# A change to a kernel

A Trainium2 kernel in Tile. Each change is traced through the code before it is run; then its result is given, and at the end why.

## The inputs

From the reference program:

~~~python
D_MODEL = 1024
BATCH = 1
SEQ = 256
DEPTH = 2
D_FF = 2816
DN_HEADS = 4
DN_HEAD_DIM = 128
DN_KEY_DIM = DN_HEADS * DN_HEAD_DIM
DN_VAL_DIM = DN_HEADS * DN_HEAD_DIM
DN_CONV = 4
DN_CHUNK = 64
CV_CHANNELS = 512
CV_KERNEL = 31
MLA_HEADS = 4
MLA_Q_LORA = 384
MLA_KV_LORA = 256
MLA_NOPE = 128
MLA_ROPE = 64
MLA_V = 128
ATTN_BLOCK = 128
ROPE_THETA = 10000.0
N_BRANCHES = 3
DEEPNORM_ALPHA = (2 * DEPTH) ** 0.25
DEEPNORM_BETA = (8 * DEPTH) ** -0.25
NORM_EPS = 1e-5
IN_SIZES = (DN_KEY_DIM, DN_KEY_DIM, DN_VAL_DIM, DN_VAL_DIM, DN_HEADS, DN_HEADS,
            2 * CV_CHANNELS, MLA_Q_LORA, MLA_KV_LORA, MLA_ROPE, N_BRANCHES * D_MODEL)
D_IN = sum(IN_SIZES)
DEPTH_2 = 1
D_MIX = D_MODEL
D_LRU = D_MIX // 2
D_ATTN = D_MIX - D_LRU
N_LRU_BLOCKS = 8
LRU_BLOCK = D_LRU // N_LRU_BLOCKS
CONV_WIDTH = 4
LRU_C = 8.0
N_HEADS = 8
HEAD_DIM = D_ATTN // N_HEADS
MOBA_BLOCK = 256
MOBA_TOPK = 3
Q_CHUNK = 32
REL_BUCKETS = 32
REL_MAX_DIST = 128
N_GROUPS = 4
EXPERTS_PER_GROUP = 8
def setup_inputs(seed=0):
    out = dict(first_inputs(seed))
    for name, value in second_inputs(seed + 1).items():
        if name != "x":
            out[name + "_2"] = value
    return out
def setup_inputs(seed=0):
    import zlib
    import numpy as np
    out = dict(_drawn_inputs(seed))
    spreads = {}
    factors = {'b_gate': 8.0,
     'dn_a_log': 3.704,
     'dn_norm_w': 27.286,
     'cv_glu_b': 8.0,
     'cv_dw_b': 8.0,
     'cv_ln_g': 8.0,
     'cv_ln_b': 8.0,
     'cv_b_pw2': 8.0,
     'mla_q_norm_w': 8.0,
     'mla_kv_norm_w': 8.0,
     'b_ada_2': 3.498,
     'conv_b_2': 6.182,
     'w_gate_a_2': 2.793,
     'b_gate_a_2': 55.992,
     'b_gate_x_2': 8.0,
     'norm_lru_g_2': 8.0,
     'norm_attn_g_2': 8.0,
     'ln1_b_2': 2.717,
     'b_router_group_2': 56.506,
     'b_router_expert_2': 54.953,
     'ln2_b_2': 2.76}
    for name, (base, spread) in spreads.items():
        noise = np.random.default_rng([zlib.crc32(name.encode()), seed]).standard_normal(out[name].shape)
        drawn = base * np.exp(spread * noise) if base else spread * noise
        out[name] = jnp.asarray(drawn.astype(out[name].dtype))
    for name, factor in factors.items():
        out[name] = (out[name] * factor).astype(out[name].dtype)
    return out
~~~

## The kernel

This version passes the check below. Parts that the changes do not touch are left out, as marked.

~~~python
import numpy as np
from contextlib import ExitStack
import concourse.bass as bass
import concourse.tile as tile
from concourse import mybir
F32 = mybir.dt.float32
F32R = mybir.dt.float32r
I32 = mybir.dt.int32
AF = mybir.ActivationFunctionType
OP = mybir.AluOpType
AX = mybir.AxisListType
PSUM = bass.MemoryType.PSUM
UNIT = 1024
# ... lines 14 to 18 left out
        self.units = []
# ... lines 20 to 29 left out
def rows(w, k):
# ... lines 31 to 40 left out
    tiles = [[rows(w, k)[:, c:c + 128] for k in range(nk)] for c in cols]
# ... lines 42 to 52 left out
    tiles = lambda c0, n: [c0 + 128 * i for i in range(n)]
# ... lines 54 to 79 left out
    ], axis=1)
# ... lines 81 to 99 left out
    before = np.zeros((128, 240))
# ... lines 101 to 109 left out
V_OWN, V_BEF, V_TAP, V_INV, N_CONV = 0, 240, 480, 720, 976
M_ID, M_UP, M_LOW, M_LEV, M_NEG, M_LEV_T, N_CONST = 0, 1, 2, 3, 10, 11, 12 * 128
# ... lines 112 to 125 left out
def moe_units(lay, p):
    router = np.concatenate([p["w_router_group_2"], p["w_router_expert_2"]], axis=1)
    lay.add([rows(router, k) for k in range(8)])
    for e in range(32):
        w1, w3, w2 = p["w1_2"][e], p["w3_2"][e], p["w2_2"][e]
# ... lines 131 to 141 left out
    ], axis=1)
# ... lines 143 to 155 left out
        self.tiles = tiles
# ... lines 157 to 162 left out
class K:
    def __init__(self, ctx, tc, ap):
        self.tc, self.nc, self.ap = tc, tc.nc, ap
        nc = self.nc
        P = lambda name, bufs, **k: ctx.enter_context(tc.tile_pool(name=name, bufs=bufs, **k))
        self.const = P("const", 1)
# ... lines 169 to 182 left out
        self.sums = P("sums", 4, space=PSUM)
# ... lines 184 to 189 left out
        self.cm = self.const.tile([128, N_CONST], F32, name="cm")
        nc.sync.dma_start(self.cm[:, :128], ap["consts"][:, :128])
        self.ident = self.mask(M_ID)
# ... lines 193 to 201 left out
    def later(self):
        ins = self.nc.sync.dma_start(self.cm[:, 128:], self.ap["consts"][:, 128:])
        self.after(ins, self.fetched)
        self.cv = self.const.tile([128, 1024], F32, name="cv", tag="cv", bufs=1)[:, :N_CONV]
# ... lines 206 to 209 left out
    def ta(self, name, dt=F32):
        return self.pa.tile([128, 512], dt, name=name, tag="pa")
    def t2(self, name, dt=F32):
        return self.pb.tile([128, 512], dt, name=name, tag="pb")
# ... lines 214 to 221 left out
    def unit(self, n=UNIT, where="w", gain=None, behind=None):
# ... lines 223 to 225 left out
        ins = nc.sync.dma_start(raw[:, :n], self.ap["wpk"][u][:, :n])
# ... lines 227 to 236 left out
        if where == "w":
            wh = self.wh_p.tile([128, UNIT], F32R, name="wh")
            wl = self.wl_p.tile([128, UNIT], F32R, name="wl")
        elif where == "g":
            w = self.gt.tile([128, 2, UNIT], F32R, name="wg", tag="gate")
            wh, wl = w[:, 0], w[:, 1]
        else:
            wh, wl = (self.bt.tile([128, UNIT], F32R, name=n, tag=n) for n in ("bh", "bl"))
        hi, lo = self.split(wh[:, :n], wl[:, :n], raw[:, :n], gain)
        last = self.hold.pop() if where == "w" and self.hold else None
        for ins, other in zip((hi, lo), last or ()):
            self.after(ins, other)
        return wh, wl
    def after(self, ins, other):
        self.tc.add_manual_dep(ins.ins, other.ins.name,
                               mybir.DependencyInfo(mybir.DependencyClass.NoSync, mybir.DependencyReason.DATA),
                               reason="order")
    def mm3(self, out, a, b, start, stop, skip=False):
        nc = self.nc
        (ah, al), (bh, bl) = a, b
        nc.tensor.matmul(out, ah, bh, start=start, stop=False, skip_group_check=skip)
        nc.tensor.matmul(out, ah, bl, start=False, stop=False, skip_group_check=skip)
        return nc.tensor.matmul(out, al, bh, start=False, stop=stop, skip_group_check=skip)
# ... lines 260 to 265 left out
    def warm(self, n, behind, *operands, tag="tr"):
        p = self.bank(tag)
        for _ in range(n):
            ins = self.nc.tensor.matmul(p, *operands, start=True, stop=True)
            self.after(ins, behind)
            behind = ins
# ... lines 272 to 276 left out
    def gen_a(self, xT, ncol, use, tag="gu", nk=8):
        xh, xl = xT
        nc = self.nc
        if nk == 8:
            for c in range(0, ncol, 2):
                s = self.ta("both").rearrange("p (j t) -> p j t", j=2)
                for j in range(2):
                    wh, wl = self.unit()
                    p = self.bank(tag)
                    for k in range(8):
                        ks = slice(128 * k, 128 * k + 128)
# ... lines 288 to 296 left out
        for c in range(0, ncol, 2):
            p = self.bank(tag).rearrange("p (j t) -> p j t", j=2)
            for j in range(2):
                if (c + j) % per == 0:
                    wh, wl = self.unit(min(per, ncol - c - j) * nk * 128)
# ... lines 302 to 309 left out
    def gen_b(self, xT, n, use, tag="gu", nk=8, where="w"):
        xh, xl = xT
        per = UNIT // n
        units = []
        for t in range(2):
            p = self.bank(tag)
            ts = slice(128 * t, 128 * t + 128)
            for k in range(nk):
                if t == 0 and k % per == 0:
                    units.append(self.unit(min(per, nk - k) * n, where[len(units) % len(where)]))
                wh, wl = units[k // per]
# ... lines 321 to 326 left out
    def residual(self, acc, xT, t):
        ts = slice(128 * t, 128 * t + 128)
# ... lines 329 to 333 left out
    def out_b(self, xT, acc, nk=8, pat="wwgwbwwg"):
        xh, xl = xT
        units = [self.unit(where=pat[k]) for k in range(nk)]
        for t in range(2):
            ts = slice(128 * t, 128 * t + 128)
            for k in range(nk):
                wh, wl = units[k]
# ... lines 341 to 344 left out
    def ffn(self, xT, coef, part, feed=None, rows=None):
        nc, nch = self.nc, 11
        xh, xl = xT
        acc = self.acc_banks()
        units = {}
# ... lines 350 to 358 left out
        def products(g, c, t, ds):
            for d in ds:
                wh, wl = units[c][d // 2]
                s = slice(512 * (d % 2), 512 * (d % 2) + 512)
                ts = slice(128 * t, 128 * t + 128)
                ins = self.mm3(g, (xh[:, d, ts], xl[:, d, ts]), (wh[:, s], wl[:, s]), d == 0, d == 7, bool(feed))
            return ins
        def gu(c, t, *prev):
# ... lines 367 to 389 left out
        def down(c, t):
            hh, hl = hid.pop((c, t))
            for half in range(2):
                for k in range(2):
                    wh, wl = units[c][4 + k]
                    s = slice(512 * half, 512 * half + 512)
                    ks = slice(128 * k, 128 * k + 128)
# ... lines 397 to 400 left out
        if feed:
# ... lines 402 to 407 left out
            gs = [self.bank("gu") for _ in range(2)]
# ... lines 409 to 449 left out
    def rsqrt(self, out, in_, add, mul=1.0):
        nc, n = self.nc, in_.shape[-1]
        v = self.sm(n, "rsv")
        nc.vector.tensor_scalar(v, in_, mul, add, op0=OP.mult, op1=OP.add)
# ... lines 454 to 460 left out
    def stats(self, src, eps, behind=None):
# ... lines 462 to 471 left out
    def norm_out(self, accs, eps, gb):
        nc = self.nc
        o = [self.gt.tile([128, 2, 1024], F32, name="o", tag="gate")[:, 0] for _ in range(2)]
        st, ins = [], None
        for acc in accs:
            mu, rs = self.stats(acc, eps, ins)
            shift = self.sm(1, "shift")
            ins = nc.vector.scalar_tensor_tensor(shift, mu, -1.0, rs, op0=OP.mult, op1=OP.mult)
            st.append((mu, rs, shift))
        for t, (acc, (mu, rs, shift), m) in enumerate(zip(accs, st, (512, 768))):
# ... lines 482 to 484 left out
            ins = nc.gpsimd.tensor_tensor(out=o[t][:, s], in0=o[t][:, s], in1=gb[1][:, s], op=OP.add)
# ... lines 486 to 493 left out
    def layer_norm(self, acc, eps, ln, row, xT, store=False):
# ... lines 495 to 497 left out
        for t in range(2):
            mu, rs = self.stats(acc[t], eps)
            for k in range(2):
# ... lines 501 to 504 left out
                trs, ends = self.transpose_split(n, xT, 4 * k, t)
# ... lines 506 to 516 left out
        for tr in self.turns:
            self.after(tr, ins)
        self.turns = []
    def transpose_split(self, src, xT, d0, t):
        p = self.bank("tr")
        trs = self.transposes(p, [src[:, 128 * j:128 * j + 128] for j in range(4)])
        ts = slice(128 * t, 128 * t + 128)
# ... lines 524 to 576 left out
        st.half = self.const.tile([128, 28], F32, name="half", tag="half", bufs=1)
# ... lines 578 to 591 left out
        acc = self.acc_banks()
# ... lines 593 to 607 left out
    def latents(self, st):
# ... lines 609 to 615 left out
        def use_c(t, p):
            ss = self.sm(3, "ss")
            jq = self.t2("jq")
# ... lines 619 to 622 left out
            s2 = self.sm(2, "s2")
# ... lines 624 to 634 left out
            ts = slice(128 * t, 128 * t + 128)
# ... lines 636 to 647 left out
    def qkv(self, st):
        nc = self.nc
        st.ch = {}
        C = lambda i: st.cols[:, i:i + 1]
# ... lines 652 to 668 left out
    def delta(self, st):
# ... lines 670 to 723 left out
        for t in range(2):
            ts = slice(128 * t, 128 * t + 128)
# ... lines 726 to 729 left out
            E, ET = self.ta("E"), self.ta("ET")
# ... lines 731 to 752 left out
            X, XT = self.ta("X"), self.ta("XT")
# ... lines 754 to 782 left out
            R = self.ta("R")
# ... lines 784 to 803 left out
            if t == 0:
# ... lines 805 to 810 left out
                for h in range(4):
                    nc.scalar.activation(kd[:, H[h]], pk[:, H[h]], AF.Copy, scale=ed[:, h:h + 1])
# ... lines 813 to 815 left out
                S = self.ta("S")
                nc.scalar.activation(S, pS, AF.Copy)
            else:
                pqs = self.bank("acc")
                for h in range(4):
                    nc.tensor.matmul(pqs[:, H[h]], ch["q", h][:, ts], S[:, H[h]], start=h == 0, stop=True, skip_group_check=True)
                for h in range(4):
                    nc.vector.scalar_tensor_tensor(o[:, H[h]], pqs[:, H[h]], c1(eg, h), o[:, H[h]], op0=OP.mult, op1=OP.add)
            st.o.append(o)
            yield
    def delta_out(self, st):
        nc = self.nc
        st.yT = self.new_bT()
        for t in range(2):
            o = st.o[t]
            ss = self.sm(4, "sso")
            jq = self.t2("jq")
            for h in range(4):
                hs = slice(128 * h, 128 * h + 128)
                nc.scalar.activation(jq[:, hs], o[:, hs], AF.Square, accum_out=ss[:, h:h + 1])
# ... lines 836 to 847 left out
    def others(self, st):
        nc, xT, row = self.nc, st.xT, st.row
        C = lambda i: st.cols[:, i:i + 1]
# ... lines 851 to 853 left out
        for m0, m1 in ((0, 128), (128, 240)):
            p = self.bank("tr")
            nc.tensor.matmul(p[:m1 - m0], self.cv[:31, V_TAP + m0:V_TAP + m1], tap[:31], start=True, stop=True)
            u = self.t2("U")
            nc.scalar.activation(u[:m1 - m0], p[:m1 - m0], AF.Copy)
            U.append(u)
        hc = [self.t2("hc") for _ in range(2)]
        def use_glu(c, p):
            i = c // 2
            sg = self.t1("sgl")
            nc.scalar.activation(sg, p[:, 1], AF.Tanh, scale=0.5, bias=st.half[:, i:i + 1])
# ... lines 865 to 869 left out
        def conv():
            ht, kk, ns = [], [], []
            for t in range(2):
                pt = self.bank("tr")
# ... lines 874 to 876 left out
                ht.append(h)
            yield
            def forward(t):
                for u, (m0, m1) in zip(U, ((0, 128), (128, 240))):
                    p = self.bank("tr")
                    n = m1 - m0
                    nc.tensor.matmul(p[:n], self.cv[:, V_OWN + m0:V_OWN + m1], ht[t], start=True, stop=t == 0)
                    if t:
                        nc.tensor.matmul(p[:n], self.cv[:, V_BEF + m0:V_BEF + m1], ht[0], start=False, stop=True)
# ... lines 886 to 889 left out
                    kk.append(q)
            def inverse(t):
                pt = self.bank("tr")
                nc.tensor.matmul(pt, self.cv[:, V_INV:V_INV + 128], kk[2 * t], start=True, stop=False)
                nc.tensor.matmul(pt, self.cv[:113, V_INV + 128:V_INV + 256], kk[2 * t + 1][:113], start=False, stop=True)
# ... lines 895 to 901 left out
                nc.vector.tensor_scalar(n, pt, mv[:, :1], rs, op0=OP.subtract, op1=OP.mult)
                ns.append(n)
            def turn(t):
                pt = self.bank("tr")
                self.transposes(pt, [ns[t][:, 128 * i:128 * i + 128] for i in range(4)])
                ts = slice(128 * t, 128 * t + 128)
                for i in range(4):
                    nc.scalar.activation(yc[i // 2].rearrange("p (j t) -> p j t", j=2)[:, i % 2, ts],
                                         pt[:, 128 * i:128 * i + 128], AF.Silu, scale=C(C_LNG + i), bias=C(C_LNB + i))
# ... lines 911 to 922 left out
        def gate(b):
            g = st.gate[b] = self.gt.tile([128, 8, 256], F32, name="gate", tag="gate")
            def f(c, p):
                for j in range(2):
                    i = 4 + 8 * b + c + j
                    nc.scalar.activation(g[:, c + j], p[:, j], AF.Tanh, scale=0.5, bias=st.half[:, i:i + 1])
# ... lines 929 to 936 left out
        def use_qr(t, p):
# ... lines 938 to 946 left out
            for dst, a, b, op in ((o5[:, :, :32], x1, x2, OP.subtract), (o5[:, :, 32:], x2, x1, OP.add)):
# ... lines 948 to 952 left out
            pt = self.bank("tr")
            self.transposes(pt, [ro[:, 128 * j:128 * j + 128] for j in range(4)])
            ts = slice(128 * t, 128 * t + 128)
            for j, dst in enumerate((qrT, krT)):
                nc.scalar.activation(dst.rearrange("p (j t) -> p j t", j=2)[:, :, ts],
                                     pt[:, 256 * j:256 * j + 256].rearrange("p (j t) -> p j t", j=2), AF.Copy)
        yield from self.gen_b(st.cq, 256, use_qr, nk=3)
# ... lines 960 to 965 left out
        yield from self.gen_a(st.cq, 4, keep(qn), nk=3)
        yield from self.gen_a(st.ckv, 4, keep(kn), nk=2)
        def use_v(t, p):
            v = self.t2("vv")
            nc.scalar.activation(v, p, AF.Copy)
            vv.append(v)
        yield from self.gen_b(st.ckv, 512, use_v, nk=2)
# ... lines 973 to 976 left out
        g2 = gate(2)
        oT = self.new_bT()
        yield from self.attention(st, qn, kn, vv, qrT, krT, oT, g2)
        yield from g2
# ... lines 981 to 983 left out
        yield from self.gen_a(oT, 8, first, nk=4)
# ... lines 985 to 990 left out
        yield from self.gen_a(ycT, 8, second, nk=4)
        st.z = []
        def use_z(t, p):
# ... lines 994 to 998 left out
            st.z.append(z)
        yield from self.gen_b(xT, 512, use_z)
        yield from gate(0)
    def attention(self, st, qn, kn, vv, qrT, krT, oT, between):
        nc = self.nc
        sc = 192.0 ** -0.5
        neg = self.mask(M_NEG)
        for i in range(2):
# ... lines 1007 to 1011 left out
            banks = [self.bank("tr") for _ in range(nk)]
            P = [self.t2("P") for _ in range(nk)]
            sv, pv = [], []
            for h in range(4):
                s = banks[h * nk // 4][:, (h * w) % 512:(h * w) % 512 + w]
                sv.append(s)
                pv.append(P[h * nk // 4][:, (h * w) % 512:(h * w) % 512 + w])
# ... lines 1019 to 1021 left out
            for b, bk in enumerate(banks):
                v = bk.rearrange("p (h k) -> p h k", h=n)
                nc.vector.tensor_add(v[:, :, w - 128:], v[:, :, w - 128:], neg[:, None, :].to_broadcast([128, n, 128]))
                nc.vector.tensor_reduce(m[:, n * b:n * b + n], v, axis=AX.X, op=OP.max)
            nc.vector.tensor_scalar_mul(nm, m, -sc)
            for h in range(4):
                nc.scalar.activation(pv[h], sv[h], AF.Exp, scale=sc, bias=nm[:, h:h + 1], accum_out=sums[:, h:h + 1])
# ... lines 1029 to 1034 left out
            for kt in range(nk):
                pp = self.bank("tr")
# ... lines 1037 to 1039 left out
                PT.append(t)
            po = self.bank("tr")
# ... lines 1042 to 1065 left out
    def ada(self, part):
        nc = self.nc
        if part == 0:
            self.mod2 = self.const.tile([128, 2, 48], F32, name="mod2")
        if part == 3:
            cols = self.cols2 = self.const.tile([128, N_COLS2], F32, name="cols2", tag="cols", bufs=1)
            nc.sync.dma_start(cols, self.ap["mix2cols"])
            self.lam = self.const.tile([128, 12], F32, name="lam")
# ... lines 1074 to 1078 left out
        c = [self.ta("c") for _ in range(2)]
# ... lines 1080 to 1082 left out
        for i in range(12):
            j = 12 * part + i
            for k in range(2):
                raw = self.ta("ada")
                nc.sync.dma_start(raw, self.ap["wada"][j][:, 512 * k:512 * k + 512])
                ins = nc.vector.scalar_tensor_tensor(raw, raw, 1.0, c[k], op0=OP.mult, op1=OP.mult,
                                                     accum_out=self.mod2[:, k, j:j + 1])
                self.after(ins, self.behind)
# ... lines 1091 to 1102 left out
    def mod_rows(self, js, g=None, behind=None):
        nc = self.nc
        if g is None:
            g = self.gt.tile([128, 8, 256], F32, name="mrow", tag="gate").rearrange("p a b -> p (a b)")
        out = []
        for n, j in enumerate(js):
            for half in range(2):
                p = self.bank("tr")
                for i in range(4):
                    col = self.mod[:, 8 * j + 4 * half + i:8 * j + 4 * half + i + 1]
                    ins = nc.tensor.matmul(p[:, 128 * i:128 * i + 128], col.to_broadcast([128, 128]), self.ident,
                                           start=True, stop=True)
                    if behind:
                        self.after(ins, behind)
                nc.scalar.activation(g[:, 1024 * n + 512 * half:1024 * n + 512 * half + 512], p, AF.Copy)
            out.append(g[:, 1024 * n:1024 * n + 1024])
        return out
    def norm_mod(self, src, eps, gb, h, js, xT, rows=None, ready=None):
        nc = self.nc
        sc, sh = (self.mod[:, 8 * j:8 * j + 8] for j in js)
        half = [slice(512 * k, 512 * k + 512) for k in range(2)]
        lows = []
        def back(t):
            ts = slice(128 * t, 128 * t + 128)
            for x, r in zip(xT, rows[t]):
# ... lines 1128 to 1138 stand in the diff
            s1, s2, w = self.sm(2, "s1"), self.sm(2, "s2"), self.sm(6, "w")
            for s, xk, k in zip(half, x, range(2)):
                n = self.t2("n")
                nc.vector.scalar_tensor_tensor(n, xk, mu, gb[0][:, s], op0=OP.subtract, op1=OP.mult)
                nc.vector.scalar_tensor_tensor(h[t][:, s], n, rs, gb[1][:, s], op0=OP.mult, op1=OP.add,
                                               accum_out=s1[:, k:k + 1])
# ... lines 1145 to 1182 stand in the diff
            if t and not rows:
# ... lines 1184 to 1189 stand in the diff
        cols = self.cols2
        C = lambda i: cols[:, i:i + 1]
        flat = lambda p: p.rearrange("p j t -> p (j t)")
        sp, hb = self.lam[:, :4], self.lam[:, 4:]
        vv = []
        def use_v(t, p):
            v = self.t2("vv")
            nc.scalar.activation(v, p, AF.Copy)
            vv.append(v)
        gv = self.gen_b(xT, 512, use_v, where="ppqq")
        self.warm(4, next(gv), self.ident, self.cm[:, :512])
# ... lines 1201 to 1203 left out
        g1, = self.mod_rows((2,))
        bias = self.gt.tile([128, 8, 2, 128], F32, name="bias", tag="gate")
        nc.sync.dma_start(bias.rearrange("p a b c -> p (a b c)"), self.ap["relbias"])
        nc.vector.tensor_add(bias[:, :, 1], bias[:, :, 1], self.mask(M_NEG)[:, None, :].to_broadcast([128, 8, 128]))
# ... lines 1208 to 1212 left out
        def use_k(c, p):
            for j in range(2):
                t = self.ta("kz")
# ... lines 1216 to 1221 left out
        def use_x(c, p):
# ... lines 1223 to 1230 left out
            xc.append(o)
        la, gi = [], []
        def gates():
# ... lines 1234 to 1236 left out
            wg = [self.ta("wg") for _ in range(2)]
            for k in range(2):
                nc.scalar.activation(wg[k], raw[:, 512 * k:512 * k + 512], AF.Copy)
            for c in range(0, 4, 2):
                yield
                for k, lst in enumerate((la, gi)):
                    p = self.bank("gu")
                    o = self.ta("rg")
                    for j in range(2):
# ... lines 1246 to 1248 left out
                        nc.scalar.activation(o[:, js], p[:, js], AF.Tanh, bias=hb[:, 4 * k + c + j:4 * k + c + j + 1], scale=0.5)
                        if k == 0:
                            nc.vector.tensor_scalar(o[:, js], o[:, js], 1.0, sp[:, c + j:c + j + 1], op0=OP.add, op1=OP.mult)
                    lst.append(o)
            yield
        hs = []
        def lru():
            aa2, ah = [], []
            for i in range(2):
                th, a2, a = self.ta("th"), self.ta("a2"), self.ta("a")
                nc.scalar.activation(th, la[i], AF.Tanh)
                nc.scalar.activation(a2, la[i], AF.Exp, scale=2.0)
# ... lines 1261 to 1264 left out
                aa2.append(a2)
                ah.append(a)
            for i in range(2):
                nc.scalar.activation(aa2[i], aa2[i], AF.Sqrt)
            for i in range(2):
                nc.vector.tensor_mul(gi[i], gi[i], aa2[i])
                hl = self.ta("hl")
# ... lines 1272 to 1274 left out
                hs.append(hl)
        mT, aT = self.new_bT(), self.new_bT()
        rs, ra = self.sm(2, "rs4"), self.sm(2, "ra")
        def attention(i):
# ... lines 1279 to 1284 left out
            for hg in range(2):
                Ps = [self.t2("P") for _ in range(nk)]
                for b in range(nk):
                    bk = self.bank("acc" if i else "tr")
# ... lines 1289 to 1293 left out
                    bsl = bias[:, h0:h0 + n, 2 - nk:].rearrange("p h b k -> p h (b k)")
                    nc.vector.scalar_tensor_tensor(v3(Ps[b]), v3(bk), 0.125, bsl, op0=OP.mult, op1=OP.add)
                    nc.vector.tensor_reduce(nm[:, h0:h0 + n], v3(Ps[b]), axis=AX.X, op=OP.max, negate=True)
                for m in range(4):
                    hh = 4 * hg + m
                    Ph = Ps[m * nk // 4][:, (m * w) % 512:(m * w) % 512 + w]
                    nc.scalar.activation(Ph, Ph, AF.Exp, bias=nm[:, hh:hh + 1], accum_out=sums[:, hh:hh + 1])
                    sv.append(Ph)
                yield
            for hg in range(2):
                for kt in range(nk):
                    pp = self.bank("tr")
# ... lines 1306 to 1308 left out
            po = self.bank("tr")
# ... lines 1310 to 1318 left out
            ss, jq = self.sm(1, "ssa"), self.t2("jq")
            nc.scalar.activation(jq, o, AF.Square, accum_out=ss)
# ... lines 1321 to 1324 left out
        def use_y(c, p):
            if c:
                ys.append(flat(p))
            else:
                g = self.t2("gel")
                nc.scalar.activation(g, flat(p), AF.Copy)
                ys.append(g)
        def joined():
            for i, src in enumerate(ys):
# ... lines 1334 to 1339 left out
                nc.scalar.activation(sq, hs[i], AF.Square)
                sqs.append(sq)
# ... lines 1342 to 1346 left out
        lru()
        next(y)
        joined()
        acc, units, part = {}, [self.unit(where=w, gain=C(D_NA + i)) for i, w in enumerate("wwww")], {}
        units += [self.unit(where=w, gain=C(D_NL + i)) for i, w in enumerate("wwpp")]
# ... lines 1352 to 1362 stand in the diff
            nc.vector.scalar_tensor_tensor(r, p, n[:, t:t + 1], g1[:, s], op0=OP.mult, op1=OP.mult)
            return r
        half = [slice(512 * k, 512 * k + 512) for k in range(2)]
        def attended(t):
            for k, p in enumerate(out(aT, t, range(4))):
# ... lines 1368 to 1371 left out
        pn = self.bank("gu")
        for t in range(2):
            for j in range(2):
                nc.tensor.matmul(pn[:, t:t + 1], sqs[0][:, 256 * j + 128 * t:256 * j + 128 * t + 128], self.ones,
                                 start=j == 0, stop=j == 1)
        self.rsqrt(rs, pn[:, :2], 1e-5, 1.0 / 512)
        acc[0] = out(mT, 0, range(4, 8))
        def res(t, q):
# ... lines 1380 to 1386 stand in the diff
        return res
    def cuts(self, tile):
        at = 0
        def cut(p, n):
            nonlocal at
# ... lines 1392 to 1394 left out
    def router(self, xT, late):
# ... lines 1396 to 1400 left out
        nc.vector.tensor_add(fold, self.ident[:72, :36], self.ident[:72, 36:72])
# ... lines 1402 to 1407 left out
        wide = lambda a, n: a.to_broadcast([128, 2, n])
# ... lines 1409 to 1411 left out
        wx = self.wh_p.tile([128, UNIT], F32R, name="wh")[:, :576].rearrange("p (k n) -> p k n", k=8)
        r3 = raw[:, :288].rearrange("p (k n) -> p k n", k=8)
        nc.scalar.activation(wx[:, :, :36], r3, AF.Copy)
        self.after(nc.vector.tensor_sub(wx[:, :, 36:], r3, wx[:, :, :36].bitcast(F32)), self.squares)
        p = self.bank("gu")[:72, :256]
# ... lines 1417 to 1419 left out
        lt = self.t1("lt")
        self.behind = nc.scalar.activation(lt[:72], p, AF.Identity, bias=rb[:72, :1])
        L = self.bank("gu")[:, :72].rearrange("p (t n) -> p t n", t=2)
        for t in range(2):
            self.logits = nc.tensor.matmul(L[:, t], lt[:72, 128 * t:128 * t + 128], fold, start=True, stop=True)
        groups = new(4)
# ... lines 1426 to 1432 stand in the diff
            m, hot, place = new(1), new(n), new(1)
            nc.vector.tensor_reduce(m, x, axis=AX.X, op=OP.max)
            nc.vector.tensor_tensor(out=hot, in0=x, in1=wide(m, n), op=OP.is_equal)
            nc.vector.tensor_tensor(out=hot, in0=hot, in1=down[:, :, :n], op=OP.mult)
            nc.vector.tensor_reduce(place, hot, axis=AX.X, op=OP.max)
            nc.vector.tensor_tensor(out=hot, in0=hot, in1=wide(place, n), op=OP.is_equal)
            return m, hot
        mg, hg = best(g4, 4)
        E = new(32)
# ... lines 1442 to 1444 left out
            nc.vector.tensor_tensor(out=E[:, t].rearrange("p (g e) -> p g e", g=4),
                                    in0=e32[:, t].rearrange("p (g e) -> p g e", g=4),
                                    in1=hg[:, t].unsqueeze(2).to_broadcast([128, 4, 8]), op=OP.add)
        m1, A = best(E, 32)
        nc.vector.scalar_tensor_tensor(E, A, 4.0 * NEG, E, op0=OP.mult, op1=OP.add)
# ... lines 1450 to 1461 stand in the diff
            nc.vector.tensor_tensor(out=H, in0=B, in1=wide(w2, 32), op=OP.mult)
            nc.vector.tensor_add(G, G, H)
            gx = mo.tile([128, 2, 64], F32R, name="gx")
            self.split(gx[:, :, :32], gx[:, :, 32:], G)
            return gx
        return A, B, weights
    def moe(self, xT, rows, late, h):
        nc, tc = self.nc, self.tc
        self.stage.close()
        mo = self.mo = self.stage.enter_context(tc.tile_pool(name="mo", bufs=1))
        pool_ps = self.psums
        pool_ps.close()
        self.ps = pool_ps.enter_context(tc.tile_pool(name="ps1", bufs=1, space=PSUM))
        acc = self.opened
# ... lines 1476 to 1481 left out
        cut = self.cuts(self.wl_p.tile([128, UNIT], F32R, name="wl"))
        before, ones, er, C, M, C2, act, before2, hot = (
            cut(p, n) for p, n in ((128, 128), (128, 128), (32, 32), (128, 66), (128, 128), (128, 128), (64, 4), (32, 64), (64, 136)))
# ... lines 1485 to 1489 left out
        nc.vector.memset(one_f, 1.0)
        for ins in (nc.vector.tensor_sub(before, self.mask(M_UP), self.ident),
                    nc.vector.tensor_scalar(ones, self.ident, 0.0, 1.0, op0=OP.mult, op1=OP.add),
                    nc.vector.tensor_scalar_mul(zeros, self.ident, 0.0),
                    nc.vector.tensor_copy(er, ef),
# ... lines 1495 to 1501 stand in the diff
        nc.scalar.activation(M[:, :, 32:], M[:, :, :32].bitcast(F32), AF.Copy)
        for t in range(2):
            nc.vector.tensor_tensor_scan(C[:, t, 1:], one_f, M[:, t, :32].bitcast(F32), 0.0, op0=OP.mult, op1=OP.add)
        mm = nc.tensor.matmul
        upto = self.bank("gu")[:1, :32]
        for t in range(2):
            mm(upto, ones[:, :1], C[:, t, 1:], start=t == 0, stop=t == 1)
        pe = self.bank("gu")[:64, :4]
# ... lines 1510 to 1513 left out
            mm(pe[:, 2:], C2[:, t], ones[:, :2], start=t == 0, stop=t == 1)
        base = self.bank("tr")[:, :64].rearrange("p (t e) -> p t e", t=2)
        for t in range(2):
            mm(base[:, t], before, M[:, t, :32], start=True, stop=False)
            if t:
# ... lines 1519 to 1529 stand in the diff
        raw_tiles = [self.raw_p.tile([128, UNIT], F32, name="raw") for _ in range(3)]
        held = [mo.tile([128, UNIT], F32, name="held%d" % n) for n in range(4)]
        for _ in range(2):
            more = self.gt.tile([128, 2, 1024], F32, name="raw", tag="gate")
            raw_tiles += [more[:, i] for i in range(2)]
# ... lines 1535 to 1544 left out
        def parts(raw, q, behind=(), to=None):
            if to:
                wh, wl = to
            elif q < 2:
                wh, wl = ahead[q]
            elif q < 4:
                wh, wl = new_w()
            else:
                wh, wl = (self.bt.tile([128, UNIT], F32R, name=n, tag=n) for n in ("bh", "bl"))
            hi = nc.scalar.activation(wh, raw, AF.Copy)
            lo = nc.vector.tensor_sub(wl, raw, wh.bitcast(F32))
            for ins, other in zip((hi, lo), behind):
                self.after(ins, other)
            return wh, wl
        def load(e, q):
            return parts(fetch(e, q), q)
        new_w = lambda: (self.wh_p.tile([128, UNIT], F32R, name="wh"), self.wl_p.tile([128, UNIT], F32R, name="wl"))
# ... lines 1562 to 1564 left out
        e = entry(opens, 0)
        early = [fetch(e, q) for q in range(4)]
        st, end, t1, t2, act2 = S[:, 0:1], S[:, 1:2], S[:, 4:8], S[:, 8:12], S[:, 12:16]
# ... lines 1568 to 1572 left out
        rank = self.bank("gu")
        nc.scalar.activation(before2.rearrange("p (a b) -> p a b", a=2), before[:32, None, :32].bitcast(F32).to_broadcast([32, 2, 32]), AF.Copy)
        self.warm(2, mm(rank[:64, :4], before2, act[:32], start=True, stop=True), *idle)
        key = S[:, 16:20]
        nc.vector.scalar_tensor_tensor(key, act.bitcast(F32), 64.0, rank[:64, :4], op0=OP.mult, op1=OP.subtract)
        nc.vector.tensor_tensor(out=hot[:, :, :32], in0=key.unsqueeze(2).to_broadcast([64, 4, 32]),
                                in1=self.down[:64, None, :].to_broadcast([64, 4, 32]), op=OP.is_equal)
        pl = self.bank("gu")[:32, :132]
        mm(pl[:, :128].rearrange("p (c j) -> p c j", c=4), er, hot[:32, :, :32], start=True, stop=True)
        self.warm(2, mm(pl[:, 128:], ones[:32, :32], act[:32], start=True, stop=True), *idle)
        pos = mo.tile([128, 2, 2], F32, name="pos")
        P = self.wl_p.tile([128, UNIT], F32R, name="wl").rearrange("p (t r) -> p t r", t=2)
        jk = self.t1("jk")
        for t in range(2):
            for i, X in enumerate((A, B)):
                nc.vector.scalar_tensor_tensor(jk[:, :32], base[:, t], 1.0, X[:, t], op0=OP.mult, op1=OP.mult,
                                               accum_out=pos[:, t, i:i + 1])
        def place(s, behind=None):
            nonlocal placed
            for t in range(2):
                ins = nc.vector.tensor_scalar(P[:, t, s], iota[:, s], pos[:, t, 0:1], None, op0=OP.is_equal)
                if behind:
                    self.after(ins, behind)
                placed = nc.vector.scalar_tensor_tensor(P[:, t, s], iota[:, s], pos[:, t, 1:2], P[:, t, s].bitcast(F32),
                                                        op0=OP.is_equal, op1=OP.add)
        placed = None
# ... lines 1599 to 1606 left out
        nc.vector.tensor_reduce(R[:, :, 33], six, axis=AX.X, op=OP.max)
# ... lines 1608 to 1614 left out
        listed = nc.vector.tensor_copy(table, R[:, :, :32])
        place(slice(256, 512), listed)
        def gather(xs, s, per, bank):
            n = s.stop - s.start
            for k in range(0, 8, per):
                for i in range(2):
                    p = bank()[:, :per * n].rearrange("p (d r) -> p d r", d=per)
                    for d in range(per):
                        for t in range(2):
                            mm(p[:, d], rows[t][i][:, 128 * (k + d):128 * (k + d) + 128], P[:, t, s], start=t == 0, stop=t == 1)
# ... lines 1625 to 1631 left out
        nc.vector.tensor_reduce(R[:, :, 32], R[:, :, :32], axis=AX.X, op=OP.max)
# ... lines 1633 to 1636 left out
        tags = iter(("tr", "gu") * 4)
# ... lines 1638 to 1641 left out
        PT = mo.tile([128, 4, 256], F32R, name="PT")
        def gates():
            self.after(nc.vector.tensor_scalar(t1, lo[:64], 129.0, end, op0=OP.add, op1=OP.is_le), placed)
            nc.vector.tensor_scalar(t2, lo[:64], 128.0, st, op0=OP.add, op1=OP.is_ge)
            nc.vector.tensor_mul(t1, t1, t2)
# ... lines 1647 to 1653 stand in the diff
            self.after(nc.vector.tensor_scalar(mask, iota[:64], st, None, op0=OP.is_ge), placed)
            nc.vector.scalar_tensor_tensor(mask, iota[:64], end, mask, op0=OP.is_lt, op1=OP.mult)
            pg = self.bank("tr")[:64]
            for t in range(2):
                mm(pg, gx[:, t], P[:, t], start=t == 0, stop=t == 1)
            mine = self.wh_p.tile([128, UNIT], F32R, name="wh")[:64]
            nc.vector.tensor_mul(mine[:, :512], mask, pg)
            yield
            pi = self.bank("tr")[:, :136]
# ... lines 1663 to 1666 left out
            for c in range(0, 4, 2):
                p = self.bank("tr")
# ... lines 1669 to 1673 left out
        def turn(h, tag="tr"):
# ... lines 1675 to 1677 left out
            split.append(self.split(hh, hl, p[:, :256]))
            return hh, hl
        split = []
        def down(w, hT, y):
            for half in range(2):
                s = slice(512 * half, 512 * half + 512)
                for k in range(2):
                    ks = slice(128 * k, 128 * k + 128)
                    self.mm3(y[half], (hT[0][:, ks], hT[1][:, ks]), (w[k][0][:, s], w[k][1][:, s]), False, k == 1, True)
        def finish(c, y):
            for half in range(2):
                s = slice(512 * half, 512 * half + 512)
                nc.vector.tensor_mul(yg[:, s], y[half], g2[:, s])
# ... lines 1691 to 1704 left out
        def gu(g, c, w, ds):
            for d in ds:
                s = slice(512 * (d % 2), 512 * (d % 2) + 512)
                i = self.mm3(g, (chunks[c][0][:, d], chunks[c][1][:, d]), (w[d // 2][0][:, s], w[d // 2][1][:, s]),
# ... lines 1709 to 1718 left out
        def first(e, follow, fill):
            g = self.bank("gu")
            for d in range(8):
                if d == 4:
                    next_two(follow)
                gu(g, 0, early, (d,))
# ... lines 1725 to 1730 left out
        def item(c, j, e, prev, follow, y):
            w = ahead + [load(e, q) for q in (2, 3)]
            wd = kept if c and j == 1 else [load(prev, q) for q in (4, 5)]
            g = one("gu")
            hT = then(gu(g, c, w, range(4)), h)
            next_two(follow)
            i = gu(g, c, w, range(4, 8))
# ... lines 1738 to 1740 left out
        def edge(c, e, follow, y):
            g = one("gu")
            hT = then(gu(g, c, ahead, range(2)), h)
            i = gu(g, c, ahead, range(2, 4))
            w = ahead + [parts(held[q - 2], q, split[-1]) for q in (2, 3)]
            wd = [parts(held[q - 2], q, split[-1]) for q in (4, 5)]
            if c < 3:
                g2 = one("tr")
                with tc.issue_after(i.ins):
                    i = gu(g2, c + 1, w, range(4))
            with tc.issue_after(i.ins):
                i = gu(g, c, w, range(4, 8))
# ... lines 1753 to 1762 left out
            hT = turn(h2, "gu")
            i = gu(g2, c + 1, w, range(4, 5))
# ... lines 1765 to 1767 left out
            gu(g2, c + 1, w, range(5, 8))
            finish(c, y)
            hidden(h, g2, c + 1, 0)
        flat = table.rearrange("p c j -> p (c j)")
        rest = gather(x1, slice(256, 512), 2, lambda: self.bank(next(tags)))
        tags = iter(("tr", "tr", "gu") * 6)
# ... lines 1774 to 1779 left out
        ps = self.ps = pool_ps.enter_context(tc.tile_pool(name="ps2", bufs=1, space=PSUM))
        parts_yg = self.gt.tile([128, 2, 1024], F32R, name="parts", tag="gate")
        parts_yg = [parts_yg[:, i] for i in range(2)]
        for c in range(4):
            y = [ps.tile([128, 512], F32, name="y", tag="y", bufs=2) for _ in range(2)]
# ... lines 1785 to 1804 left out
    def opening(self, h):
        def ready(t):
            if t == 0:
                self.opened = self.acc_banks()
            return self.seed(self.opened[t], [h[t][:, 512 * k:512 * k + 512] for k in range(2)])
        return ready
def body(ctx, tc, ap):
# ... lines 1812 to 1822 left out
    rows = None
    for l in range(2):
        acc = k.ffn(xT, c1, 2 * l, feed() if l == 0 else None, rows)
        xT = k.new_xT()
        rows = k.layer_norm(acc, e1, "ln1", l, xT, True)
        acc = k.mixer1(l, xT, c1, rows)
        xT = k.new_xT()
        rows = k.layer_norm(acc, e1, "ln2", l, xT)
        acc = k.ffn(xT, c1, 2 * l + 1, None, rows)
        if l == 0:
            xT = k.new_xT()
            rows = k.layer_norm(acc, e1, "ln3", l, xT)
# ... lines 1835 to 1843 left out
    rows = [[k.bt.tile([128, 1024], F32R, name=n, tag=n) for n in ("bh", "bl")] for _ in range(2)]
    late = k.norm_mod(res, e2, k.norm_rows("ln4", 0), h, (4, 3), xT, rows, k.opening(h))
    for _ in range(2):
        next(late)
    acc = k.moe(xT, rows, late, h)
# ... lines 1849 to 1863 left out
    half = 32
# ... lines 1865 to 1897 left out
~~~

## The check

Each version is built for the chip and then run in the instruction-level simulator with its race detector on. The run must end, and the outputs must be finite and agree with the reference within bounds. A version can fail by a data race, a semaphore race, a deadlock, NaN or inf, wrong values, a read of memory that it has not written, or a refusal by the build. The simulator fills memory that was never written with NaN and refuses most reads of bytes that still belong to an earlier tile. Tile gives a tile its slot at its first write; tiles of one tag take their slots in the order in which the code first writes them, while other ready work may be reordered; a deadlock over slots is found when the kernel is built. The race detector takes semaphore waits and drains, with what follows from them, as order. Queue order serves between TensorE's matmuls and transposes, except in the row-tile case below; on another engine it does not order a compute instruction's write after an earlier compute instruction's read, whatever the distance. It also counts as data races, when nothing orders them, two engines on one PSUM bank and 32-partition quadrant, reads included; two matmuls from different row tiles of one tiling mode into one bank and quadrant; and two Pool instructions in which different Q7 cores both read or both write the same 16 partitions, the cores being counted from each operand's start partition. A wait on an engine's compute instruction covers its earlier compute instructions. Most reads of SBUF or PSUM bytes last written under another tensor's name are refused, padding included.

## Change 1, to the kernel above

~~~diff
--- before.py
+++ after.py
@@ -1128,11 +1128,8 @@
                 for s, k in zip(half, range(2)):
                     p = self.bank("tr")
                     for tr in self.transposes(p, [x[:, 4 * k + j, ts].bitcast(F32) for j in range(4)]):
-                        if t:
-                            self.after(tr, self.logits)
-                    ins = nc.scalar.activation(r[:, s], p, AF.Copy)
-                    if t == 0:
-                        self.after(ins, square)
+                        self.after(tr, self.logits)
+                    nc.scalar.activation(r[:, s], p, AF.Copy)
         for t in range(2):
             x = [src(t, k) for k in range(2)]
             mu, rs = self.stats(x, eps)
@@ -1145,38 +1142,42 @@
             if ready and t:
                 ready(0)
             mean = nc.vector.tensor_scalar(w[:, 0:1], s1[:, 0:1], s1[:, 1:2], -1.0 / 32768, op0=OP.add, op1=OP.mult)
-            jq, j2 = self.t2("jq"), self.t2("jq")
-            square = nc.scalar.activation(jq, h[t][:, half[0]], AF.Square, bias=w[:, 0:1], scale=1.0 / 32, accum_out=s2[:, 0:1])
-            nc.vector.tensor_scalar_mul(w[:, 4:5], w[:, 0:1], 32.0)
-            nc.vector.tensor_scalar(j2, h[t][:, half[1]], w[:, 4:5], None, op0=OP.add)
-            self.squares = nc.vector.scalar_tensor_tensor(j2, j2, 1.0 / 1024, j2, op0=OP.mult, op1=OP.mult,
-                                                       accum_out=s2[:, 1:2])
-            for ins in lows:
-                self.after(ins, self.squares)
+            jq = self.t2("jq")
+            for s, k in zip(half, range(2)):
+                if t and k:
+                    j2 = self.t2("jq")
+                    nc.vector.tensor_scalar_mul(w[:, 4:5], w[:, 0:1], 32.0)
+                    nc.vector.tensor_scalar(j2, h[t][:, s], w[:, 4:5], None, op0=OP.add)
+                    self.squares = nc.vector.scalar_tensor_tensor(j2, j2, 1.0 / 1024, j2, op0=OP.mult, op1=OP.mult,
+                                                                  accum_out=s2[:, k:k + 1])
+                else:
+                    square = nc.scalar.activation(jq, h[t][:, s], AF.Square, bias=w[:, 0:1], scale=1.0 / 32,
+                                                  accum_out=s2[:, k:k + 1])
+            if t:
+                for ins in lows:
+                    self.after(ins, self.squares)
             nc.vector.tensor_scalar(w[:, 1:2], s2[:, 0:1], s2[:, 1:2], 1e-5, op0=OP.add, op1=OP.add)
             nc.gpsimd.tensor_tensor(out=w[:, 2:3], in0=w[:, 1:2], in1=self.mhalf[:, :1], op=OP.pow)
             nc.vector.tensor_scalar(w[:, 3:4], w[:, 0:1], w[:, 2:3], 32.0, op0=OP.mult, op1=OP.mult)
-            if t and rows:
-                back(0)
             ts = slice(128 * t, 128 * t + 128)
             for s, k in zip(half, range(2)):
                 v = self.t2("v")
                 nc.scalar.activation(v, h[t][:, s], AF.Identity, bias=w[:, 3:4], scale=w[:, 2:3])
                 p = self.bank("tr")
                 trs = self.transposes(p, [v[:, 128 * j:128 * j + 128] for j in range(4)])
-                u = self.t2("u").rearrange("p (d t) -> p d t", d=4)
+                u = (self.ta if rows and k else self.t2)("u").rearrange("p (d t) -> p d t", d=4)
                 for j in range(4):
                     d = 4 * k + j
                     pj = p[:, 128 * j:128 * j + 128]
-                    if j < 2 and (t or not rows):
-                        nc.vector.tensor_scalar(u[:, j], pj, sc[:, d:d + 1], sh[:, d:d + 1], op0=OP.mult, op1=OP.add)
+                    if k if rows and t == 0 else j < 2:
+                        ins = nc.vector.tensor_scalar(u[:, j], pj, sc[:, d:d + 1], sh[:, d:d + 1], op0=OP.mult, op1=OP.add)
+                        if rows and t == 0:
+                            lows.append(ins)
                     else:
                         nc.scalar.activation(u[:, j], pj, AF.Identity, bias=sh[:, d:d + 1], scale=sc[:, d:d + 1])
                 ends = self.split(xT[0][:, 4 * k:4 * k + 4, ts], xT[1][:, 4 * k:4 * k + 4, ts], u)
                 if rows and t == 0:
                     lows.append(ends[1])
-                    if k:
-                        self.warm(2, trs[-1], self.ident, self.cm[:, :512], tag="gu")
             if ready and t:
                 for ins in ready(1):
                     self.after(ins, ends[0])
@@ -1184,6 +1185,7 @@
                 self.hold = [ends] * 2 + [None] * 2
             yield
         if rows:
+            back(0)
             back(1)
     def mixer2(self, xT, h, ln):
         nc = self.nc
@@ -1352,11 +1354,11 @@
         def out(x, t, ks):
             ts = slice(128 * t, 128 * t + 128)
             acc = [self.bank("acc") for _ in range(2)]
-            for half in range(2):
-                for k in ks:
-                    wh, wl = units[k]
-                    s = slice(512 * half, 512 * half + 512)
-                    self.product = self.mm3(acc[half], (x[0][:, k % 4, ts], x[1][:, k % 4, ts]), (wh[:, s], wl[:, s]), k == ks[0], k == ks[-1])
+            order = [(k, half) for k in ks for half in range(2)] if t == 0 else [(k, half) for half in range(2) for k in ks]
+            for k, half in order:
+                wh, wl = units[k]
+                s = slice(512 * half, 512 * half + 512)
+                self.mm3(acc[half], (x[0][:, k % 4, ts], x[1][:, k % 4, ts]), (wh[:, s], wl[:, s]), k == ks[0], k == ks[-1])
             return acc
         def gated(p, t, n, s):
             r = self.ta("r")
@@ -1380,7 +1382,6 @@
             if t and q == 0:
                 attended(1)
                 acc[1] = out(mT, 1, range(4, 8))
-                self.warm(3, self.product, self.ident, self.cm[:, :512], tag="gu")
             r = gated(acc[t][q], t, rs, half[q])
             nc.vector.tensor_add(r, r, part[t, q])
             return r
@@ -1426,7 +1427,6 @@
         nc.scalar.activation(groups, L[:, :, :4], AF.Copy)
         for _ in late:
             pass
-        self.g2, = self.mod_rows((5,), self.const.tile([128, 1024], F32, name="g2", tag="cv", bufs=1), self.logits)
         g4, e32 = L[:, :, :4], L[:, :, 4:]
         down = self.down[:, None, :].to_broadcast([128, 2, 32])
         def best(x, n):
@@ -1450,12 +1450,12 @@
         m2, B = best(E, 32)
         def weights(behind):
             dg, gs, d, w1, w2, G, H = new(4), new(1), new(1), new(1), new(1), new(32), new(32)
-            self.after(nc.vector.tensor_tensor(out=dg, in0=groups, in1=wide(mg, 4), op=OP.subtract), behind)
+            self.after(nc.vector.tensor_tensor(out=dg, in0=groups, in1=wide(mg, 4), op=OP.subtract), behind[0])
             nc.scalar.activation(dg, dg, AF.Exp)
-            nc.vector.tensor_reduce(gs, dg, axis=AX.X, op=OP.add)
-            self.after(nc.vector.tensor_sub(d, m2, m1), behind)
+            self.after(nc.vector.tensor_reduce(gs, dg, axis=AX.X, op=OP.add), behind[1])
+            self.after(nc.vector.tensor_sub(d, m2, m1), behind[0])
             nc.scalar.activation(d, d, AF.Exp)
-            nc.vector.scalar_tensor_tensor(w1, d, 1.0, gs, op0=OP.add, op1=OP.mult)
+            self.after(nc.vector.scalar_tensor_tensor(w1, d, 1.0, gs, op0=OP.add, op1=OP.mult), behind[1])
             nc.vector.reciprocal(w1, w1)
             nc.vector.tensor_mul(w2, w1, d)
             nc.vector.tensor_tensor(out=G, in0=A, in1=wide(w1, 32), op=OP.mult)
@@ -1495,7 +1495,6 @@
                     nc.vector.tensor_scalar_mul(C[:, :, :1], self.ident[:, :2].unsqueeze(2), 0.0)):
             self.after(ins, self.squares)
         A, B, weights = self.router(xT, late)
-        g2 = self.g2
         idle = self.ident_r, xT[0][:, :2]
         dup = lambda a: a.unsqueeze(2).to_broadcast([128, 2, 2, 32])
         nc.vector.tensor_tensor(out=M.rearrange("p t (d e) -> p t d e", d=2)[:, :, 0], in0=A, in1=B, op=OP.add)
@@ -1519,11 +1518,12 @@
                 mm(base[:, t], ones, M[:, 0, :32], start=False, stop=False)
             for u in range(2):
                 mm(base[:, t], ones, C[:, u, :32], start=False, stop=u == 1)
+        g2, = self.mod_rows((5,), self.const.tile([128, 1024], F32, name="g2", tag="cv", bufs=1), self.logits)
         none = mo.tile([1, 34], F32, name="none")
         nc.vector.scalar_tensor_tensor(none[:, :32], upto, 0.0, one_f[:1], op0=OP.is_equal, op1=OP.mult,
                                        accum_out=none[:, 32:33])
         opens = mo.tile([1, 1], I32, name="opens")
-        nc.vector.tensor_scalar_mul(opens, none[:, 32:33], 6.0)
+        opened = nc.vector.tensor_scalar_mul(opens, none[:, 32:33], 6.0)
         u0 = self.next_unit
         raws = 0
         h = self.t1("h")
@@ -1647,7 +1647,7 @@
             nc.vector.tensor_scalar(t2, key, 64.0, None, op0=OP.is_lt)
             nc.vector.tensor_tensor(out=hot[:, :, 32:], in0=t1.unsqueeze(2).to_broadcast([64, 4, 2]),
                                     in1=t2.unsqueeze(2).to_broadcast([64, 4, 2]), op=OP.mult)
-            gx = weights(placed)
+            gx = weights((opened, listed))
             for _ in range(4):
                 yield
             mask = own[:64, 0]
~~~

### Trace

1. The hunks in order.
- `back(t)`: all transposes go after `self.logits`; the edge to `square` is dropped.
- Squares: ACT does both halves except t=1,k=1; the `lows` edges apply only at t=1.
- `back(0)` leaves the t=1 trip; `u` comes from tag "pa" when `rows and k`; the modulate ops change engine; a `warm` on "gu" goes.
- `back(0)` now stands before `back(1)`.
- `out`: k-major order at t=0; `self.product` goes.
- `res`: the `warm` on `self.product` goes.
- `router`: the `mod_rows((5,), ...)` call goes.
- `weights`: `behind` becomes a pair.
- `moe`: `g2 = self.g2` goes; `mod_rows` comes after the `base` matmuls, on tag "tr"; `opened` is named.
- `gates`: `weights((opened, listed))`.

2. Squares. At t=0, `square` runs twice into `jq`, filling `s2[:, 0:1]` and `s2[:, 1:2]`, each with the sum of ((h − mean)/32)². The DVE form at t=1,k=1 gives (h − mean)²/1024, the same quantity. Both columns are written before `w[:, 1:2]` reads them. Tile orders the two writes to `jq`. `self.squares` is now set only at t=1; its readers in `moe` and `router` come after two `next(late)` calls, which cover t=0 and t=1.

3. `lows` edges. `lows` now also holds the four DVE modulates of t=0,k=1, which read a "tr" bank and write `u` in "pa". They queue behind `self.squares` of t=1. Does that instruction need them? It needs `src(1, k)`, that is `attended(1)` and `out(mT, 1, ...)` on "acc" banks, tiles `r` in "pa", and `n`, `jq`, `j2` in "pb". Between t=0's transposes and the squares no printed line takes a "tr" bank. The k=0 `u` in "pb" was already held until `ends[1]`; the k=1 `u` moves to "pa" and is first written after the squares. The pool sizes are left out; no printed line forms a cycle.

4. Engine choice. `k if rows and t == 0 else j < 2` gives ACT for k=0 and DVE for k=1 at t=0 with rows; other trips use `j < 2`. Both forms compute `pj * sc + sh`. DVE may read PSUM, and Tile serializes two engines on one bank tile.

5. `back(0)`. It writes `rows[0]`, now during `for _ in late: pass` in `router`, after `self.logits` is assigned. The logits need `xT`, not `rows[0]`. The reader `gather` comes later in the code, so the write precedes it.

6. `out` at t=0 alternates half 0, half 1 for k=0,1,…; the halves are separate "acc" tiles. Each gets `start` at `ks[0]` and `stop` at `ks[-1]`. The Trainium skill, "PSUM — Partial Sum Buffer", says a first matmul clears bits only in its own bank, so the two groups do not disturb each other. Both removed `warm` blocks wrote junk banks that nothing read, and no other instruction was hung behind them.

7. `weights`. `opened` and `listed` are DVE instructions issued before `gates` runs. `weights` writes tiles from `new`, which feed `gx`; neither `opens` nor `table` depends on `gx` in the printed lines. The edges point backwards in code order and close no loop.

8. The moved `mod_rows`. `moe` closes `self.psums` and opens `tc.tile_pool(name="ps1", bufs=1, space=PSUM)`. Tiles of tag "tr" are now first written in this order: the four banks of `back(0)` and `back(1)`, then `base = self.bank("tr")`, then mod_rows' bank for half 0, then its bank for half 1. In the passing code both mod_rows banks came before `base`. The readers of `base` are the `pos` ops: `scalar_tensor_tensor(jk[:, :32], base[:, t], 1.0, X[:, t], ...)`. So `base` holds its slot until those finish.

9. How many "tr" slots are there? The definition of `bank` is left out. `attention` holds `banks = [self.bank("tr") for _ in range(nk)]` with nk up to 2, so "tr" had at least two slots before `moe`. The bank count: `acc` (`self.opened`) holds four of eight banks. In `moe`, `L` in "gu" is read after `groups`, and `upto` and `pe` are "gu" tiles; `tags = iter(("tr", "tr", "gu") * 6)` alternates with two "tr" in a row. In the passing code, were any "tr" tiles taken between `base` and its readers? `self.warm(2, mm(rank...), *idle)` and `self.warm(2, mm(pl...), *idle)` use the default `tag="tr"`, and both stand in the code before the `pos` ops. So the passing code already writes two further "tr" tiles while `base` lives.

10. Case of two slots. `base` holds one. mod_rows half 0 takes the other, four matmuls write it, the ACT copy into `g2[:, 0:512]` frees it; half 1 repeats into `g2[:, 512:1024]`; then the two warm banks follow. The copies need only `self.mod`, `ident`, `self.logits` and the "cv" slot, whose earlier tile has its readers in `others`, long finished. Nothing waits on `base` being freed.

11. Case of one slot. mod_rows' matmuls wait for the `pos` ops. Those need `base`, `A`, `B` and the `jk` slot; none of these needs `g2`, mod_rows or a warm. Tile may run `rank` and `pl` matmuls ahead since they are other ready work on "gu". The `pos` ops finish, `base` is freed, and mod_rows, then the warms, take the slot. The printed lines give no cycle here either.

12. `g2` is written in full by the two copies, 1024 columns, before `finish` reads `g2[:, s]`; that closure binds the new local. `edge` has its own local `g2`. The edge from mod_rows' matmuls to `self.logits` points backwards. The ACT neighbours of the copies (`M[:, :, 32:]` copy, `before2`) touch other tiles.

13. Space. One 512-column `u` changes pool among fixed slots; tag sizes are unchanged. `g2` keeps tag "cv". PSUM tags are the same.

14. Weighing. No step found a fault that is certain. Values are unchanged by steps 2, 4 and 6. The possible fault is a slot deadlock at build: the "tr" bank of t=0,k=1 held until `self.squares` (step 3), or mod_rows behind `base`. The riskiest new access is mod_rows' "tr" write while `base` lives; it is closed by the `pos` line, `scalar_tensor_tensor(jk[:, :32], base[:, t], 1.0, X[:, t], ...)`, which frees `base` without needing `g2`. The forecast is a pass.

Verdict before the run: it passes the check (chance of passing: 74 in 100).

### Result

The version deadlocked.

~~~text
DeadlockException: Deadlock detected!
Tile acc_13974 (needed by I-13978, InstActivation from kernel.py::515) is waiting for a slot of tag 'acc' (without tag= or offset=, a tile's tag is its name) of pool 'sums' (bufs=4); all of that tag's slots are held by acc_13892, acc_13893, acc_13924, acc_13925.
If the tiles on a line above must be live at the same time, raise bufs= for their tag or give some of them another tag.
  line 1893, in kernel: with tile.TileContext(nc) as tc:
~~~

## Trying a fix

The message says an activation at left-out line 515, likely `seed`, wants acc_13974 while all four "acc" slots stay held, likely by the two `out` calls of `res(1, 0)`. Their readers are the `gated` ops, each needing an `r` from tag "pa". At t=0, k=1 the change puts `u` in "pa" ahead of those `r` tiles. `lows.append(ins)` makes every write of `u`, its first included, wait for `self.squares` of t=1. That op needs `h[1]`, hence `src(1, k)`, hence those later `r` tiles: a cycle of slot order and edges, which step 3 denied. One repair is to let `u` be first written without t=1. Returning `u` to "pb" would only put it ahead of t=1's `n`; freeing the modulate of `j` 0 keeps the other edges.

~~~diff
--- before.py
+++ after.py
@@ -1172,5 +1172,5 @@
                     if k if rows and t == 0 else j < 2:
                         ins = nc.vector.tensor_scalar(u[:, j], pj, sc[:, d:d + 1], sh[:, d:d + 1], op0=OP.mult, op1=OP.add)
-                        if rows and t == 0:
+                        if rows and t == 0 and j:
                             lows.append(ins)
                     else:
~~~

The modulate of `j` 0 needs only t=0's transposes and `self.mod`, so `u` takes its slot before the `r` tiles and the cycle opens. Its slot then stays held until `ends[1]`, past t=1's squares, so "pa" needs room for it beside the live `r` tiles; earlier phases hold more such tiles at once. The "tr" bank also stays held, but nothing printed before the squares wants one. A fault in the moved `mod_rows` may still show. Chance of passing: 82 in 100.

The patched version passed the check.

The run confirms that freeing the first modulate of t=0, k=1 opens the cycle; the patched version was not run on a chip. The patch cures the fault and gives up one edge: the `j` 0 modulate may now run before `self.squares`. Dropping `lows.append(ins)` would free all four. Which calls own the "acc" tiles, whether `attended` reads its two through `gated`, and what line 515 does, stay guesses at left-out lines. No hunk was tested alone.

## Why change 1 failed

The deciding rule comes from the description of the check: tiles of one tag are first written in code order. Before the change, the t=0 trip's `u` was written by ACT, with no edge to the squares. Of the split, `ends[1]` alone was queued behind them, and it writes `xT[1]` and only reads `u`, so `u` was first written without waiting for the t=1 trip.

On a chip. The build stops while the instructions are being ordered, so no program exists and nothing reaches a chip.

The trace in hindsight. Step 3 stood on the fault and closed it. It listed "tiles `r` in "pa"" among what `self.squares` needs, wrote that the k=1 `u` "moves to "pa" and is first written after the squares", and concluded "no printed line forms a cycle". That conclusion is false. The step looked at which slots are held and never applied the first-write order within a tag. The printed lines were enough, and no pool size was needed.

Step 14 inherited the error. It suspected the held "tr" bank, yet the patched version still holds that bank, through its three remaining edges, and passes. It ranked `mod_rows` behind `base` as riskiest, yet the patched version keeps that placement and builds.

Two counts are also wrong, without bearing on the result. Step 8 speaks of four banks of `back(0)` and `back(1)`, but each call takes four "tr" banks, two parts of `xT` times two halves, so there are eight. Step 13 moves one `u`, but `rows and k` holds in both trips, so two tiles named `u` move to "pa".

To carry over. When a change adds an ordering edge that delays the first write of a tile, list everything that the instruction it waits for depends on, through other tiles too. Check whether any of those inputs is a tile of the same tag that the code writes later; if so, the build deadlocks whatever `bufs` is.
